# A change to a kernel

A Trainium2 kernel in Tile. Each change is traced through the code before it is run; then its result is given, and at the end why.

## The inputs

From the reference program:

~~~python
D_MODEL = 2048
BATCH = 1
SEQ = 256
DEPTH = 2
CHUNK = 64
Q_BLOCK = 128
N_MIXERS = 2
CONV_WIDTH = 31
N_HEADS = 16
QK_NOPE_DIM = 128
QK_ROPE_DIM = 64
V_HEAD_DIM = 128
Q_LORA_RANK = 512
KV_LORA_RANK = 512
D_FF = 4 * D_MODEL
ROPE_THETA = 10000.0
NORM_EPS = 1e-6
LN_EPS = 1e-5
N_CONV_LAYERS = (DEPTH + 1) // 2
N_MLA_LAYERS = DEPTH // 2
kernel_name = "hybrid_conformer_conv_mla_sqrelu_trunk"
_drawn_inputs = setup_inputs
def setup_inputs(seed: int = 0) -> dict:
    key = jax.random.key(seed)
    ks = iter(jax.random.split(key, 32))
    f32 = jnp.float32
    def dense(shape, fan_in):
        return jax.random.normal(next(ks), shape, f32) * (fan_in ** -0.5)
    def gain(shape):
        return 1.0 + 0.02 * jax.random.normal(next(ks), shape, f32)
    def bias(shape):
        return 0.02 * jax.random.normal(next(ks), shape, f32)
    Nc, Nm, D = N_CONV_LAYERS, N_MLA_LAYERS, D_MODEL
    x = jax.random.normal(next(ks), (BATCH, SEQ, D), f32)
    positions = jnp.broadcast_to(jnp.arange(SEQ, dtype=jnp.int32)[None, :], (BATCH, SEQ))
    return {
        "x": x,
        "positions": positions,
        "norm_mixer_g": gain((DEPTH, D)),
        "norm_mlp_g": gain((DEPTH, D)),
        "conv_w_pw1": dense((Nc, D, 2 * D), D),
        "conv_b_pw1": bias((Nc, 2 * D)),
        "conv_w_dw": dense((Nc, CONV_WIDTH, D), CONV_WIDTH),
        "conv_b_dw": bias((Nc, D)),
        "conv_ln_g": gain((Nc, D)),
        "conv_ln_b": bias((Nc, D)),
        "conv_w_pw2": dense((Nc, D, D), D),
        "conv_b_pw2": bias((Nc, D)),
        "mla_w_in": dense((Nm, D, Q_LORA_RANK + KV_LORA_RANK + QK_ROPE_DIM), D),
        "mla_q_norm_g": gain((Nm, Q_LORA_RANK)),
        "mla_kv_norm_g": gain((Nm, KV_LORA_RANK)),
        "mla_w_q_up": dense((Nm, Q_LORA_RANK, N_HEADS * (QK_NOPE_DIM + QK_ROPE_DIM)), Q_LORA_RANK),
        "mla_w_kv_up": dense((Nm, KV_LORA_RANK, N_HEADS * (QK_NOPE_DIM + V_HEAD_DIM)), KV_LORA_RANK),
        "mla_w_o": dense((Nm, N_HEADS * V_HEAD_DIM, D), N_HEADS * V_HEAD_DIM),
        "mlp_w1": dense((DEPTH, D, D_FF), D),
        "mlp_w2": dense((DEPTH, D_FF, D), D_FF),
        "final_norm_g": gain((D,)),
    }
def setup_inputs(seed=0):
    import zlib
    import numpy as np
    out = dict(_drawn_inputs(seed))
    spreads = {}
    factors = {'norm_mixer_g': 4.019,
     'conv_b_pw1': 4.105,
     'conv_ln_g': 3.94,
     'conv_ln_b': 4.626,
     'conv_b_pw2': 2.671,
     'mla_q_norm_g': 8.0,
     'mla_kv_norm_g': 8.0,
     'final_norm_g': 2.905}
    for name, (base, spread) in spreads.items():
        noise = np.random.default_rng([zlib.crc32(name.encode()), seed]).standard_normal(out[name].shape)
        drawn = base * np.exp(spread * noise) if base else spread * noise
        out[name] = __import__('jax').numpy.asarray(drawn.astype(out[name].dtype))
    for name, factor in factors.items():
        out[name] = (out[name] * factor).astype(out[name].dtype)
    return out
~~~

## The kernel

This version passes the check below. Parts that the changes do not touch are left out, as marked.

~~~python
import math
from contextlib import ExitStack
from fractions import Fraction
import concourse.bass as bass
import concourse.tile as tile
from concourse import mybir
from concourse._compat import with_exitstack
from concourse.masks import make_identity
F32 = mybir.dt.float32
F32R = mybir.dt.float32r
BF16 = mybir.dt.bfloat16
I32 = mybir.dt.int32
AF = mybir.ActivationFunctionType
ALU = mybir.AluOpType
AX = mybir.AxisListType
P = 128
D = 2048
KC = D // P
T = 2
S = T * P
FF = 4 * D
NB = 512
NNB = D // NB
W = 31
PAD = W - 1
H = 16
DN = 128
DR = 64
DV = 128
QR = 512
KR = 512
CHUNK = 64
HALVES = 2
PAD_CONST = 24
PAD_SMALL = 32
PAD_RIGHT = 48
PAD_KV = 8
PAD_O = 56
WB = 6
LOOK = WB // 2 - 1
LAST_PE = 22
SIDE = 2
LAST_SIDE = (3, 6, 4)
JOIN = 14
LEAD = 7
REST = (16, 18, 22)
LAST_REST = (20, 17, 0)
FILL_AT = (5, 15)
SEVENS = ((1, 3, 5, 7, 9, 11, 13),) * 3 + ((0, 2, 4, 6, 8, 10, 12),)
N_WARM = 14
N_WARM_LN = (8, 26, 14)
EPS = 1e-6
LN_EPS = 1e-5
SCALE = (DN + DR) ** -0.5
NEG = -1.0e30
TWO_PI = 2.0 * math.pi
def two_pi_parts(n, bits=6):
    rest = Fraction("6.283185307179586476925286766559005768394338798750")
    parts, lsb = [], Fraction(1, 8)
    for _ in range(n):
        q = (rest // lsb) * lsb
        parts.append(float(q))
        rest -= q
        lsb /= 1 << bits
    return parts
PI_PARTS = two_pi_parts(9)
@with_exitstack
def trunk_kernel(
    ctx: ExitStack,
    tc: tile.TileContext,
    x: bass.AP,
# ... lines 72 to 93 left out
):
    nc = tc.nc
    PSUM = bass.MemoryType.PSUM
    const = ctx.enter_context(tc.tile_pool(name="const", bufs=1))
    main = ctx.enter_context(tc.tile_pool(name="main", bufs=1))
    wpool = ctx.enter_context(tc.tile_pool(name="wpool", bufs=2))
    small = ctx.enter_context(tc.tile_pool(name="small", bufs=2))
    psum, psum_cx = {}, [ExitStack()]
    def repool(name, **banks):
        psum_cx[0].close()
        psum_cx[0] = ExitStack()
        psum.clear()
        for kind, n in banks.items():
            psum[kind] = psum_cx[0].enter_context(tc.tile_pool(name=kind + name, bufs=n, space=PSUM, reuse_waits="tile"))
    ctx.callback(lambda: psum_cx[0].close())
    const.tile([P, PAD_CONST], F32, name="pad_const")
    small.tile([P, PAD_SMALL], F32, tag="pad_small", name="pad_small", bufs=1)
    edge = ctx.enter_context(tc.tile_pool(name="edge", bufs=1, side="right"))
    pad_right = edge.tile([P, PAD_RIGHT], F32, name="pad_right")
    nc.gpsimd.memset(pad_right, 0.0)
    uid = [0]
    def nm(s):
        uid[0] += 1
        return f"{s}_{uid[0]}"
    def acc_tile():
        return psum["acc"].tile([P, NB], F32, tag="acc", name=nm("acc"))
    def tr_tile():
        return psum["tr"].tile([P, NB], F32, tag="tr", name=nm("tr")) if "tr" in psum else acc_tile()
    def load(srcs, nj):
        raw = wpool.tile([P, nj, sum(src.shape[-1] for src in srcs)], F32, tag="raw", name=nm("raw"), bufs=3)
        at = 0
        for src in srcs:
            nc.sync.dma_start(raw[:, :, at : at + src.shape[-1]], src)
            at += src.shape[-1]
        return raw
    def split_half(raw, h, eng):
        _, nj, cols = raw.shape
        js = slice(h * nj // 2, (h + 1) * nj // 2)
        hi = wpool.tile([P, nj // 2, cols], F32R, tag="hi", name=nm("hi"), bufs=WB)
        lo = wpool.tile([P, nj // 2, cols], F32R, tag="lo", name=nm("lo"), bufs=WB)
        nc.scalar.activation(hi, raw[:, js, :], AF.Copy)
        eng.tensor_tensor(lo, raw[:, js, :], hi.bitcast(F32), op=ALU.subtract)
        return hi, lo
    def split(raw, eng):
        half = raw.shape[1] // 2
        parts = [split_half(raw, h, eng) for h in range(2)]
        def at_j(j):
            hi, lo = parts[j // half]
            return hi[:, j % half, :], lo[:, j % half, :]
        return at_j
    def load_split(srcs, nj):
        return split(load(srcs, nj), nc.vector)
    def rows(w, k0, nk, c0, n):
        return w[k0 * P : (k0 + nk) * P, c0 : c0 + n].rearrange(
            "(j p) n -> p j n", p=P
        )
    def mm3(ps, sh, sl, mh, ml, start, stop):
        nc.tensor.matmul(ps, sh, mh, start=start, stop=False)
        nc.tensor.matmul(ps, sl, mh, start=False, stop=False)
        nc.tensor.matmul(ps, sh, ml, start=False, stop=stop)
    def hi_part(ps, hi, scale=1.0):
        nc.scalar.activation(hi, ps, AF.Copy, scale=scale)
    def lo_part(ps, hi, lo, scale=None):
        if scale is None:
            nc.vector.tensor_tensor(lo, ps, hi.bitcast(F32), op=ALU.subtract)
        else:
            nc.vector.scalar_tensor_tensor(
                out=lo, in0=ps, scalar=scale, in1=hi.bitcast(F32), op0=ALU.mult, op1=ALU.subtract
            )
    def rsqrt(ms, n, eps, name):
        v = small.tile([P, n], F32, tag=f"v{name}", name=nm("v"))
        y = small.tile([P, n], F32, tag=f"y{name}", name=nm("y"))
        t = small.tile([P, n], F32, tag=f"t{name}", name=nm("t"))
        nc.vector.tensor_scalar(v, ms, scalar1=eps, scalar2=None, op0=ALU.add)
        nc.scalar.activation(t, v, AF.Sqrt)
        nc.vector.reciprocal(y, t)
        nc.vector.scalar_tensor_tensor(out=t, in0=y, scalar=-0.5, in1=y, op0=ALU.mult, op1=ALU.mult)
        nc.vector.tensor_tensor(t, t, v, op=ALU.mult)
        nc.vector.scalar_tensor_tensor(out=y, in0=t, scalar=1.5, in1=y, op0=ALU.add, op1=ALU.mult)
        return y
    def warm(fn):
        w = small.tile([P, 1], F32, tag="warm", name=nm("warm"))
        nc.scalar.activation(w, ident[:, 0:1], fn)
    def keep_warm(src, n):
        pt = acc_tile()
        for i in range(n):
            nc.tensor.transpose(pt[:, i % 4 * P : (i % 4 + 1) * P], src, ident)
    def rms_rstd(ssq, n_parts, dim, name):
        ms = small.tile([P, T], F32, tag=f"ms{name}", name=nm("ms"))
        if n_parts > 1:
            nc.vector.tensor_reduce(ms, ssq, axis=AX.X, op=ALU.add)
            nc.vector.tensor_scalar(ms, ms, scalar1=1.0 / dim, scalar2=None, op0=ALU.mult)
        else:
            nc.vector.tensor_scalar(ms, ssq[:, :, 0], scalar1=1.0 / dim, scalar2=None, op0=ALU.mult)
        return rsqrt(ms, T, EPS, name)
    def to_T(src, k0, hi, lo, gain, pt=None):
# ... lines 190 to 197 left out
        ps = [pt[:, j * S : (j + 1) * S] for j in range(2)]
# ... lines 199 to 203 left out
    xs = main.tile([P, T, D], F32, name="xs")
# ... lines 205 to 212 left out
    ident = const.tile([P, P], F32, name="ident")
    make_identity(nc, ident)
    def stage_rows(pool, srcs, queue):
        stage = pool.tile([P, P], F32, tag="stage", name=nm("stage"), bufs=6)
        at = 0
        for v, r in srcs:
            queue.dma_start(stage[at : at + r, :], v.rearrange("a (c p) -> (a c) p", p=P))
            at += r
        return stage
    def turn(dst, stage):
        n = dst.shape[-1]
        pt = tr_tile()
        nc.tensor.transpose(pt[:, :n], stage[:n, :], ident[:n, :n])
        nc.vector.tensor_copy(dst, pt[:, :n])
    n_vecs, n_vecs2 = (sum(r for _, r in v) for v in (vec_rows, vec_rows2))
    vecs = const.tile([P, n_vecs], F32, name="vecs")
    vecs2 = const.tile([P, n_vecs2], F32, name="vecs2")
# ... lines 230 to 234 left out
    def right_pool(name, bufs):
        xt_cx[0].close()
        xt_cx[0] = ExitStack()
        return xt_cx[0].enter_context(tc.tile_pool(name=name, bufs=bufs, side="right", reuse_waits="tile"))
    ctx.callback(lambda: xt_cx[0].close())
    def open_xt(name):
        pool = right_pool(name, 1)
        xt[:] = [
            pool.tile([P, KC // NNB, 2 * S], F32R, name=nm("xt")) for _ in range(NNB)
        ]
# ... lines 245 to 248 left out
    scratch = main.tile([P, NB], F32, name="scratch")
    xh_kt = lambda k, t: xh(k)[:, t * P : (t + 1) * P]
    xl_kt = lambda k, t: xl(k)[:, t * P : (t + 1) * P]
    def residual_stage(last, gain, r_scale=None):
        ssq = small.tile([P, T, NNB], F32, tag="ssq", name=nm("ssq")) if last else None
        def add(n, ps, t):
            sl = slice(n * NB, (n + 1) * NB)
            if r_scale is None:
                nc.vector.tensor_tensor(xs[:, t, sl], ps[t], xs[:, t, sl], op=ALU.add)
            else:
                nc.vector.scalar_tensor_tensor(
                    out=xs[:, t, sl], in0=ps[t], scalar=r_scale[:, t : t + 1], in1=xs[:, t, sl],
                    op0=ALU.mult, op1=ALU.add,
                )
        def prepare(n, only=None):
            sl = slice(n * NB, (n + 1) * NB)
            if last:
                if gain is not None:
                    for j in range(2):
                        to_T(xs, 4 * n + 2 * j, xh, xl, gain)
                for t in range(T) if only is None else [only]:
                    nc.scalar.activation(scratch, xs[:, t, sl], AF.Square, accum_out=ssq[:, t, n : n + 1])
        return ssq, add, prepare
    def product_A(w, k_lo, nk, hi, lo, add, prepare, blocks=range(NNB), due=(), finish=None, before=None):
        due = list(due)
        for n in blocks:
# ... lines 275 to 277 left out
            def products(u, t):
                for j in range(4):
                    k = 4 * u + j
                    mm3(ps[t], hi(k, t), lo(k, t), *wjs[u](j), k == 0, k == nk - 1)
            for u in range(nk // 4):
                wjs.append(load_split([rows(w, k_lo + 4 * u, 4, n * NB, NB)], 4))
                if u < nk // 4 - n_end:
                    for j in range(4):
                        k = 4 * u + j
                        for t in range(T):
                            mm3(ps[t], hi(k, t), lo(k, t), *wjs[u](j), k == 0, k == nk - 1)
                while due:
                    prepare(due.pop(0))
                if u == 0 and n_end:
                    before()
# ... lines 293 to 299 left out
            else:
                for t in range(T):
                    add(n, ps, t)
                due.append(n)
        while due:
            prepare(due.pop(0))
    NPAIR = FF // P // HALVES // 2
    N_SEVEN = len(SEVENS[0])
    A11, A22, A12, S3, S1, S2, S4 = range(7)
    class Unit:
        def __init__(self, src, nj, chunks):
            self.src, self.nj, self.chunks = src, nj, chunks
    class Chunk:
        def __init__(self, prep, run, after=(), now=None, flush=False):
            self.prep, self.run, self.after, self.now, self.flush = prep, run, after, now, flush
    def hi_lo(n):
        return [wpool.tile([P, n, NB], F32R, tag=c, name=nm(c), bufs=WB) for c in ("hi", "lo")]
    def split_into(parts, src):
        nc.scalar.activation(parts[0], src, AF.Copy)
        nc.vector.tensor_tensor(parts[1], src, parts[0].bitcast(F32), op=ALU.subtract)
    def stream(units, todo):
        raws, parts, late = {}, {}, []
        def start(u):
            if u < len(units):
                raws[u] = load([units[u].src], units[u].nj)
        chunks = [(u, c) for u, unit in enumerate(units) for c in range(len(unit.chunks))]
        done = [0]
        def prep():
            n = done[0]
            if n == len(chunks):
                return
            done[0] += 1
            u, c = chunks[n]
            held = late[:]
            late.clear()
            if units[u].chunks[c].flush:
                while held:
                    held.pop(0)()
            more = units[u].chunks[c].prep(raws[u], parts.setdefault(u, {}))
            if more is not None:
                late.append(more)
            for fn in held:
                fn()
            if c == units[u].last_read:
                start(u + 3)
        for u in range(3):
            start(u)
        for n, (u, c) in enumerate(chunks):
            while done[0] < min(n + WB, len(chunks)):
                prep()
                if todo:
                    todo.pop(0)()
            if done[0] == len(chunks):
                while late:
                    late.pop(0)()
                for fn in todo[: 2 if n < len(chunks) - 1 else None]:
                    todo.remove(fn)
                    fn()
            chunk = units[u].chunks[c]
            chunk.run(parts[u])
            if chunk.now is not None:
                chunk.now()
            todo += chunk.after
        while todo:
            todo.pop(0)()
    def mlp(layer, ssq, next_gain, finish=None, before=None, last_w1=None):
        w1, w2 = mlp_w1[layer], mlp_w2[layer]
        units, nkh = [], FF // P // HALVES
        r2 = small.tile([P, T], F32, tag="r2", name=nm("r2"))
        made_stage, pre = [], []
        def up_unit(hs, c0, u, ps, after):
            def chunk(h):
                def prep(raw, parts):
                    parts[h] = hi_lo(2)
                    split_into(parts[h], raw[:, 2 * h : 2 * h + 2, :])
                def run(parts):
                    if not ps:
                        ps.extend(acc_tile() for _ in range(4))
                    wh, wl = parts.pop(h)
                    for j in range(2):
                        k = 4 * u + 2 * h + j
                        for b in range(4):
                            bs = slice(b * P, (b + 1) * P)
                            nc.tensor.matmul(ps[b], wh[:, j, bs], xhl(k), start=k == 0, stop=False)
                            nc.tensor.matmul(ps[b][:, :S], wl[:, j, bs], xh(k), start=False, stop=k == KC - 1)
                return Chunk(prep, run, after if h == 1 else [])
            unit = Unit(rows(w1, 4 * u, 4, c0, NB), 4, [chunk(h) for h in range(2)])
            unit.last_read = 1
            return unit
        def up_steps(mp, hs, sevens, p, ps, b2):
            held = {}
            def square():
                v = mp.tile([P, 2, S], F32, tag="v", name=nm("v"), bufs=2)
                for b in range(2):
                    nc.scalar.activation(v[:, b, :], ps[2 * b2 + b][:, S:], AF.Copy)
                for b in range(2):
                    nc.vector.tensor_tensor(v[:, b, :], ps[2 * b2 + b][:, :S], v[:, b, :], op=ALU.add)
                if p in sevens:
                    f = mp.tile([P, 8, P], F32, tag="W", name=nm("W"), bufs=1)
                    nc.vector.scalar_tensor_tensor(
                        out=f[:, 0:4, :].rearrange("p (b t) n -> p b (t n)", b=2), in0=v, scalar=0.0, in1=v,
                        op0=ALU.max, op1=ALU.mult,
                    )
                    nc.gpsimd.tensor_tensor(
                        f[:, 4:6, :], f[:, 0:1, :].broadcast_to([P, 2, P]), f[:, 1:3, :], op=ALU.subtract
                    )
                    nc.gpsimd.tensor_tensor(f[:, 6, :], f[:, 1, :], f[:, 5, :], op=ALU.subtract)
                    nc.gpsimd.tensor_tensor(f[:, 7, :], f[:, 3, :], f[:, 6, :], op=ALU.subtract)
                    held["src"], shape, tag, n = f[:, 1:8, :], [P, 7, P], "s", N_SEVEN
                else:
                    nc.vector.scalar_tensor_tensor(out=v, in0=v, scalar=0.0, in1=v, op0=ALU.max, op1=ALU.mult)
                    held["src"], shape, tag, n = v, [P, 2, S], "g", NPAIR - N_SEVEN
                held["hl"] = [mp.tile(shape, F32R, tag=tag + c, name=nm(tag + c), bufs=n) for c in "hl"]
            def part():
                hs[p] = held["hl"]
                split_into(hs[p], held["src"])
            return square, part
        def down_units(mp, hs, sevens, hf, n2):
            last_seven = max(sevens)
            last = hf == HALVES - 1
            if last and not made_stage:
                made_stage.append(residual_stage(True, next_gain, r2))
            nssq, _, prepare = made_stage[0] if last else (None, None, None)
            na, nb = 2 * n2, 2 * n2 + 1
            banks, seen = {}, set()
            outs = {(1, nb): "P2", (1, na): "Q3", (0, nb): "P4", (0, na): "Q0"}
            tail = last and n2 == NNB // 2 - 1 and finish is not None
            kept = []
            def xs_add(n, src, t):
                sl = slice(n * NB, (n + 1) * NB)
                nc.vector.scalar_tensor_tensor(
                    out=xs[:, t, sl], in0=src, scalar=r2[:, t : t + 1], in1=xs[:, t, sl], op0=ALU.mult, op1=ALU.add
                )
            def mm(name, sh, sl, mh, ml, stop):
                if name not in banks:
                    banks[name] = acc_tile()
                mm3(banks[name], sh, sl, mh, ml, name not in seen, stop)
                seen.add(name)
            def plain(p, k, part, n, t):
                gh, gl = (a[:, k, t * P : (t + 1) * P] for a in hs[p])
                bs = n - na
                mm(outs[t, n], gh, gl, part[0][:, bs, :], part[1][:, bs, :], p == NPAIR - 1 and k == 1)
            def early():
                s1, s5 = (mp.tile([P, NB], F32, tag="v", name=nm("v"), bufs=2) for _ in range(2))
                uv = mp.tile([P, 2, NB], F32, tag="W", name=nm("W"), bufs=1)
                u, v = uv[:, 0, :], uv[:, 1, :]
                def first():
                    nc.scalar.activation(s1, banks["P1"], AF.Copy)
                    nc.scalar.activation(s5, banks["Q5"], AF.Copy)
                    nc.vector.tensor_tensor(u, s1, banks["Q6"], op=ALU.subtract)
                    nc.vector.tensor_tensor(v, u, banks["Q7"], op=ALU.subtract)
                def second():
                    xs_add(nb, s1, 1)
                    xs_add(nb, v, 0)
                    nc.gpsimd.tensor_tensor(u, s5, u, op=ALU.subtract)
                    nc.gpsimd.tensor_tensor(v, s5, v, op=ALU.subtract)
                def third():
                    xs_add(na, u, 1)
                    xs_add(na, v, 0)
                return [first, second, third]
            def end():
                for t, n in ((0, nb), (1, nb), (1, na), (0, na)):
                    xs_add(n, banks[outs[t, n]], t)
                if last:
                    pre.extend((prepare, n) for n in (na, nb))
            def finale():
                before(nssq)
                for t in range(T):
                    for n in (nb, na):
                        for p, parts in kept:
                            for k in range(2):
                                plain(p, k, parts[k], n, t)
                        xs_add(n, banks[outs[t, n]], t)
                        prepare(n, t)
                    finish(nssq, t)
            def next_prepare():
                if pre:
                    fn, n = pre.pop(0)
                    fn(n)
            def plain_unit(p):
                def chunk(k):
                    def prep(raw, parts):
                        parts[k] = hi_lo(2)
                        split_into(parts[k], raw[:, k, :].rearrange("p (b n) -> p b n", b=2))
                    def run(parts):
                        if tail and p > last_seven:
                            if k == 0:
                                kept.append((p, parts))
                            if p == NPAIR - 1 and k == 1:
                                finale()
                            return
                        for t in range(T):
                            for n in (na, nb):
                                plain(p, k, parts[k], n, t)
                    after = []
                    if p == NPAIR - 2 and last and n2 == NNB // 2 - 1:
                        after = [next_prepare]
                    if k == 1 and p == NPAIR - 1 and not tail:
                        return Chunk(prep, run, now=end)
                    return Chunk(prep, run, after)
                return [chunk(k) for k in range(2)], 1
            def seven_unit(p):
                x, tt = [], []
                gh_gl = lambda f: (a[:, f, :] for a in hs[p])
                def run(names):
                    def fn(parts):
                        for name, f, key, i in names:
                            part = parts[key]
                            mm(name, *gh_gl(f), part[0][:, i, :], part[1][:, i, :],
                               p == last_seven and name in ("P1", "Q5", "Q6", "Q7"))
                    return fn
                def one(raw, parts):
                    x.append(raw.rearrange("p j (b n) -> p (j b) n", b=2))
                    tt.append(mp.tile([P, 2, NB], F32, tag="T", name=nm("T"), bufs=1))
                    parts["one"] = hi_lo(1)
                    nc.vector.tensor_tensor(
                        tt[0], x[0][:, 0:1, :].broadcast_to([P, 2, NB]), x[0][:, 1:3, :], op=ALU.add
                    )
                    split_into(parts["one"], x[0][:, 1:2, :])
                def two(raw, parts):
                    parts["two"] = hi_lo(2)
                    split_into(parts["two"], x[0][:, 2:4, :])
                def t13(raw, parts):
                    parts["t13"] = hi_lo(2)
                    split_into(parts["t13"], tt[0])
                    for i in range(2):
                        nc.vector.tensor_tensor(tt[0][:, i, :], tt[0][:, 0, :], x[0][:, 2 + i, :], op=ALU.add)
                def t24(raw, parts):
                    parts["t24"] = hi_lo(2)
                    return lambda: split_into(parts["t24"], tt[0])
                return [
                    Chunk(one, run([("P1", A11, "one", 0)]), flush=True),
                    Chunk(two, run([("Q3", S4, "two", 0), ("P2", A12, "two", 1)])),
                    Chunk(t13, run([("Q5", S1, "t13", 0), ("Q7", S3, "t13", 1)])),
                    Chunk(
                        t24, run([("Q6", S2, "t24", 0), ("P4", A22, "t24", 1)]),
                        now=todo_early if p == last_seven else None,
                    ),
                ], 2
            def todo_early():
                first, *others = early()
                first()
                todo[:0] = others
            made = []
            for p in range(NPAIR):
                chunks, last_read = seven_unit(p) if p in sevens else plain_unit(p)
                unit = Unit(rows(w2, hf * nkh + 2 * p, 2, na * NB, 2 * NB), 2, chunks)
                unit.last_read = last_read
                made.append(unit)
            return made
        with ExitStack() as cx:
            mp = cx.enter_context(tc.tile_pool(name=f"mp{layer}", bufs=1, reuse_waits="tile"))
            todo = []
            def norm():
                r = rms_rstd(ssq, NNB, D, "n")
                nc.vector.tensor_tensor(r2, r, r, op=ALU.mult)
            for hf in range(HALVES):
                hs, sevens = {}, SEVENS[2 * layer + hf]
                for g in range(nkh // 4):
                    ps = []
                    for u in range(KC // 4):
                        after = []
                        if u == KC // 4 - 1:
                            (sa, pa), (sb, pb) = (up_steps(mp, hs, sevens, 2 * g + b2, ps, b2) for b2 in range(2))
                            after = [sa, sb, pa, pb]
                            if g == nkh // 4 - 1 and hf == 0:
                                after.append(norm)
                            if g == nkh // 4 - 1 and hf == HALVES - 1 and last_w1 is not None:
                                after.append(last_w1)
                        units.append(up_unit(hs, (hf * nkh + 4 * g) * P, u, ps, after))
                for n2 in range(NNB // 2):
                    units += down_units(mp, hs, sevens, hf, n2)
            with tc.manual_schedule():
                stream(units, todo)
            return made_stage[0][0], [lambda fn=fn, n=n: fn(n) for fn, n in pre]
    with ExitStack() as cx:
        cv = cx.enter_context(tc.tile_pool(name="cv", bufs=1, reuse_waits="tile"))
        cv2 = cx.enter_context(tc.tile_pool(name="cv2", bufs=2, reuse_waits="tile"))
# ... lines 578 to 581 left out
        NW = W * KC // 4
        w_dw = cv.tile([P, W * KC], F32, name="w_dw")
        vecs_rows = stage_rows(cv, vec_rows, nc.scalar)
        xn = cv.tile([P, T, D], F32, tag="tok", name="xn")
        b2 = cv.tile([P, D], F32, name="b2")
        cn = cv.tile([P, T, D], F32, tag="tok", name="cn")
        sh = cv.tile([P, KC, S], F32R, name="sh")
        sl_ = cv.tile([P, KC, S], F32R, name="sl_")
        stats = cv.tile([P, T, KC // 2, 6], F32, name="stats")
        UC = 2
        NU = UC * KC
        raws, wjs = {}, {}
        def conv_load(n):
            if n < NU:
                c, k = n // UC, n % UC * 8
                raws[n] = load(
                    [rows(conv_w_pw1[0], k, 8, c * P, P), rows(conv_w_pw1[0], k, 8, D + c * P, P)], 8
                )
            elif n < NU + KC // 2:
                raws[n] = load([rows(conv_w_pw2[0], 2 * (n - NU), 2, 0, 2 * NB)], 2)
        def conv_half(n, h):
            if n < NU + KC // 2:
                wjs[n, h] = split_half(raws[n], h, nc.gpsimd if 0 < n + h and (n, h) < (NU + 1, 1) else nc.vector)
        def conv_split(n):
            conv_half(n, 0)
            conv_half(n, 1)
        def conv_w(n, j):
            half = raws[n].shape[1] // 2
            hi, lo = wjs[n, j // half]
            return hi[:, j % half, :], lo[:, j % half, :]
        def conv_mm(c, k0, nk=4):
            for k in range(k0, k0 + nk):
                wh, wl = conv_w(UC * c + k // 8, k % 8)
                for b in range(2):
                    bs = slice(b * P, (b + 1) * P)
                    o = pss[c][b][:, :S]
                    nc.tensor.matmul(o, wh[:, bs], xh(k), start=k == 0, stop=False)
                    nc.tensor.matmul(o, wh[:, bs], xl(k), start=False, stop=False)
                    nc.tensor.matmul(o, wl[:, bs], xh(k), start=False, stop=k == KC - 1)
# ... lines 621 to 624 left out
        def sum_tile():
            return psum["sum"].tile([P, NB], F32, tag="sum", name=nm("sum"))
        def ca_part(c):
            if c // 2 not in cas:
                cas[c // 2] = cv2.tile([P, 2 * S], F32, tag="ca", name=nm("ca"))
            return cas[c // 2][:, c % 2 * S : (c % 2 + 1) * S]
        def glu(c):
            ub = ubs[c] = cv2.tile([P, PAD + S], F32, tag="ub", name=nm("ub"), bufs=3)
            (nc.vector if c == KC - 1 else nc.gpsimd).memset(ub[:, 0:PAD], 0.0)
            sg = cv2.tile([P, S], F32, tag="sg", name=nm("sg"), bufs=1)
# ... lines 635 to 640 left out
            else:
                vb = cv2.tile([P, S], F32, tag="vb", name=nm("vb"), bufs=1)
                nc.scalar.activation(vb, va[:, :S], AF.Identity, bias=b_pw1[:, c : c + 1])
                nc.gpsimd.tensor_tensor(ub[:, PAD:], vb, sg, op=ALU.mult)
        def product(c, w):
            pr = cv2.tile([P, S], F32, tag="tp", name=nm("tp"), bufs=sum(LAST_SIDE))
            nc.scalar.activation(pr, ubs[c][:, w : w + S], AF.Copy, scale=tap(c, w))
            return pr
        def diag(c, w):
            dg = cv2.tile([P, P], F32, tag="dg", name=nm("dg"), bufs=LAST_PE)
            nc.scalar.activation(dg, ident, AF.Copy, scale=tap(c, w))
            return dg
        dgs, last_sum, turns = [], [], {}
        def last_products(w0, w1):
            for w in range(w0, w1):
                nc.tensor.matmul(
                    last_sum[0], dgs[w], ubs[KC - 1][:, w : w + S], start=w == 0, stop=w == LAST_PE - 1
                )
# ... lines 659 to 676 left out
        def side_sum(c):
            ps = sides[c]
            step = 1
            while step < len(ps):
                for i in range(0, len(ps) - step, 2 * step):
                    nc.gpsimd.tensor_tensor(ps[i], ps[i], ps[i + step], op=ALU.add)
                step *= 2
        def dve_tap(c):
# ... lines 685 to 695 left out
            if not left[c]:
                if c == KC - 1:
                    half = cv2.tile([P, S], F32, tag="half", name=nm("half"), bufs=1)
# ... lines 699 to 729 left out
        def to_tokens(c):
            if c % 2 == 0:
                cts[c // 2] = acc_tile() if c == KC - 2 else tr_tile()
            ct = cts[c // 2]
            for t in range(T):
                q = 2 * t + c % 2
                nc.tensor.transpose(
                    ct[:, q * P : (q + 1) * P], ca_part(c)[:, t * P : (t + 1) * P], ident
                )
        def ln_stats(c):
            fill = []
            if c % 2 == 1:
                ct = cts[c // 2]
                for t in range(T):
                    fill.append(
                        lambda t=t: nc.vector.bn_stats(stats[:, t, c // 2, :], ct[:, t * S : (t + 1) * S])
                    )
                fill.append(lambda: nc.scalar.activation(
                    cn[:, :, (c - 1) * P : (c + 1) * P], ct.rearrange("p (t n) -> p t n", t=T), AF.Copy
                ))
            return fill
# ... lines 751 to 753 left out
        for i in range(4):
            w_rows.append(cv.tile([P, P], F32, tag="stage", name=nm("stage"), bufs=6))
# ... lines 756 to 760 left out
        with tc.manual_schedule():
            warm(AF.Sqrt)
            xst = cv.tile([P, NNB, 6], F32, name="xst")
            xsq = cv.tile([P, 2], F32, name="xsq")
            xmv = cv.tile([P, 2], F32, name="xmv")
            ms0 = cv.tile([P, T], F32, name="ms0")
# ... lines 767 to 780 left out
            def norm0(n):
                for t in range(T):
                    nc.vector.tensor_scalar(
                        xn[:, t, n * NB : (n + 1) * NB], xs[:, t, n * NB : (n + 1) * NB],
                        scalar1=r0[:, t : t + 1], scalar2=None, op0=ALU.mult,
                    )
            def turn0(n):
                for j in range(2):
                    pt = acc_tile() if n == 2 else sum_tile() if n == 1 or j == 1 else None
                    to_T(xn, 4 * n + 2 * j, xh, xl, g_mix[0], pt)
# ... lines 791 to 854 left out
            mv = small.tile([P, T, 2], F32, tag="mv", name=nm("mv"))
# ... lines 856 to 861 left out
            def ln_norm(jj):
                ks = slice(2 * jj * P, (2 * jj + 2) * P)
                for t in range(T):
                    nc.vector.tensor_scalar(
                        cn[:, t, ks], cn[:, t, ks], scalar1=mv[:, t, 0:1], scalar2=rl[:, t : t + 1],
                        op0=ALU.subtract, op1=ALU.mult,
                    )
# ... lines 869 to 888 left out
            NP = KC // 2
# ... lines 890 to 918 left out
    HR = DR // 2
    with tc.tile_pool(name="rt", bufs=1, reuse_waits="tile") as rt:
        pos_i = rt.tile([P, T], I32, name="pos_i")
        nc.scalar.dma_start(pos_i, positions[0].rearrange("(t p) -> p t", p=P))
        pos = rt.tile([P, T], F32, name="pos")
        nc.vector.tensor_copy(pos, pos_i)
        fr = rt.tile([P, HR], F32, name="fr")
        nc.scalar.dma_start(fr, inv_freq[0:1, :].partition_broadcast(P))
        an = rt.tile([P, T, HR], F32, name="an")
        for t in range(T):
            nc.vector.tensor_scalar(an[:, t, :], fr, scalar1=pos[:, t : t + 1], scalar2=None, op0=ALU.mult)
        MAGIC = 1.5 * 2.0**23
        BIG = 2048.0
        k1 = rt.tile([P, T, HR], F32, name="k1")
        k2 = rt.tile([P, T, HR], F32, name="k2")
        an2 = rt.tile([P, T, HR], F32, name="an2")
        def turns(dst, src, unit):
            nc.vector.tensor_scalar(
                dst, src, scalar1=1.0 / (TWO_PI * unit), scalar2=MAGIC, op0=ALU.mult, op1=ALU.add
            )
            nc.vector.tensor_scalar(dst, dst, scalar1=MAGIC, scalar2=unit, op0=ALU.subtract, op1=ALU.mult)
        def off(dst, src, k, i):
            nc.vector.scalar_tensor_tensor(
                out=dst, in0=k, scalar=-PI_PARTS[i], in1=src, op0=ALU.mult, op1=ALU.add
            )
# ... lines 944 to 963 left out
        sin = const.tile([P, T, HR], F32, name="sin")
        cos = const.tile([P, T, HR], F32, name="cos")
# ... lines 966 to 970 left out
    with ExitStack() as cx:
        at = cx.enter_context(tc.tile_pool(name="at", bufs=1, reuse_waits="tile"))
        at2 = cx.enter_context(tc.tile_pool(name="at2", bufs=2, reuse_waits="tile"))
        def rope(dst, src, t, nh, eng):
            a, b = src[:, :, 0:HR], src[:, :, HR:DR]
            cb = cos[:, t : t + 1, :].broadcast_to([P, nh, HR])
            sb = sin[:, t : t + 1, :].broadcast_to([P, nh, HR])
            m = [at2.tile([P, 4, HR], F32, tag=f"m{i}", name=nm("m"), bufs=1)[:, :nh, :] for i in range(4)]
            eng.tensor_tensor(m[0], a, cb, op=ALU.mult)
            eng.tensor_tensor(m[1], b, sb, op=ALU.mult)
            eng.tensor_tensor(m[2], b, cb, op=ALU.mult)
            eng.tensor_tensor(m[3], a, sb, op=ALU.mult)
            eng.tensor_tensor(dst[:, :, 0:HR], m[0], m[1], op=ALU.subtract)
            eng.tensor_tensor(dst[:, :, HR:DR], m[2], m[3], op=ALU.add)
        HG = 4
        NG = H // HG
        DQ = DN + DR
        NKV = (KR + DR) // 2
        NJ = 4
        wq4 = mla_w_q_up[0].rearrange("(j p) (h n) -> p j h n", p=P, n=DQ)
        units, pieces = [], {}
        def unit(key, srcs, shape):
            pieces[key] = len(units)
            units.append((srcs, shape))
# ... lines 995 to 998 left out
        def kv_unit(g, i):
            unit(("kvu", g, i), [rows(mla_w_kv_up[0], 0, NJ, (g * HG + 2 * i) * (DN + DV), 2 * (DN + DV))],
                 [P, NJ, 2 * (DN + DV)])
        def q_units(g):
            hs = slice(g * HG, (g + 1) * HG)
            qn = ("qn", g), [wq4[:, j : j + 1, hs, :DN] for j in range(NJ)], [P, NJ, HG * DN]
            qp = ("qp", g), [wq4[:, j : j + 1, hs, DN:] for j in range(NJ)], [P, NJ, HG * DR]
            for u in (qn, qp) if g == 1 else (qp, qn):
                unit(*u)
# ... lines 1008 to 1019 left out
        def u_load(n):
            if n < len(units):
                srcs, shape = units[n]
                raw = raws[n] = wpool.tile(shape, F32, tag="raw", name=nm("raw"), bufs=3)
                for i, src in enumerate(srcs):
                    dst = raw if len(srcs) == 1 else raw[:, i : i + 1, :]
                    if len(src.shape) == 4:
                        dst = dst.rearrange("p j (h n) -> p j h n", h=src.shape[2])
                    nc.sync.dma_start(dst, src)
        def u_split(n, h):
            if n < len(units):
                parts[n, h] = split_half(raws[n], h, nc.vector)
        def w_at(key, j):
            n = pieces[key]
            half = units[n][1][1] // 2
            hi, lo = parts[n, j // half]
            return hi[:, j % half, :], lo[:, j % half, :]
        def start_unit(key, h):
            n = pieces[key]
            pending.append((n + LOOK, h))
        pending = []
        def prefetch(n=9):
            while pending and n > 0:
                n -= 1
                u, h = pending.pop(0)
                u_split(u, h)
                if h == 1:
                    u_load(u + 3)
        pad_kv = at.tile([P, PAD_KV], F32, name="pad_kv")
        nc.gpsimd.memset(pad_kv, 0.0)
        kvh = at.tile([P, KR // P, S], F32R, name="kvh")
        kvl = at.tile([P, KR // P, S], F32R, name="kvl")
        qh = at.tile([P, QR // P, S], F32R, name="qh")
        ql = at.tile([P, QR // P, S], F32R, name="ql")
        kpA = at.tile([P, S], F32R, name="kpA")
        kpB = at.tile([P, S], F32R, name="kpB")
        qpB = [at.tile([P, HG, S], F32R, name=f"qpB{i}") for i in range(2)]
# ... lines 1057 to 1067 left out
        pad_o = at.tile([P, PAD_O], F32, name="pad_o")
        nc.gpsimd.memset(pad_o, 0.0)
        oh = at.tile([P, H, S], F32R, name="oh")
        ol = at.tile([P, H, S], F32R, name="ol")
        kvh_k, kvl_k, qh_k, ql_k = (lambda k, a=a: a[:, k, :] for a in (kvh, kvl, qh, ql))
        def squares(src, dim):
            sq = small.tile([P, T, 1], F32, tag="sq", name=nm("sq"))
            for t in range(T):
                nc.scalar.activation(scratch, src[:, t, :dim], AF.Square, accum_out=sq[:, t, :])
            return sq
        def normed(src, dim, sq):
            rr = rms_rstd(sq, 1, dim, "m")
            for t in range(T):
                nc.vector.tensor_scalar(
                    src[:, t, :dim], src[:, t, :dim], scalar1=rr[:, t : t + 1], scalar2=None, op0=ALU.mult
                )
        gp = []
        kTs, vvs, qTs, qps, qpAs = {}, {}, {}, {}, {}
        def parts_tile(tag):
            return [gp[0].tile([P, HG, S], F32R, tag=tag + c, name=nm(tag + c)) for c in "hl"]
        def in_parts(o, parts, i):
            hi_part(o, parts[0][:, i, :])
            lo_part(o, parts[0][:, i, :], parts[1][:, i, :])
        def kv_piece(g, i, c):
            key = ("kvu", g, i)
            if i == 0 and c == 0:
                kTs[g] = parts_tile("kT")
                vvs[g] = gp[0].tile([P, T, HG * DV], F32, tag="vv", name=nm("vv"))
# ... lines 1096 to 1129 left out
        def qp_piece(g, t):
# ... lines 1131 to 1139 left out
            qp = at2.tile([P, HG, DR], F32, tag="qp", name=nm("qp"))
            rope(qp, qr, t, HG, nc.gpsimd)
            hl = qps[g, t] = at2.tile([P, HG, 2, DR], F32R, tag="qhl", name=nm("qhl"))
            later.append([4 if g == 0 else 3, lambda: qp_parts(qp, hl)])
        later = []
        def piece(work):
            due = list(later)
            work()
            for e in due:
                e[0] -= 1
                if e[0] == 0:
                    later.remove(e)
                    e[1]()
        def qp_parts(qp, hl):
            hi_part(qp, hl[:, :, 0, :])
            nc.gpsimd.tensor_tensor(hl[:, :, 1, :], qp, hl[:, :, 0, :].bitcast(F32), op=ALU.subtract)
        def qp_turn(g, m):
# ... lines 1157 to 1164 left out
            if m == 0:
                qpAs[g] = gp[0].tile([P, HG, S], F32R, tag="qpA", name=nm("qpA"))
# ... lines 1167 to 1170 left out
        def kv_work(g):
            return [lambda i=i, c=c: kv_piece(g, i, c) for i in range(HG // 2) for c in range(4)]
        def q_work(g):
            qn = [lambda i=i: qn_piece(g, i) for i in range(HG)]
            qp = [lambda t=t: qp_piece(g, t) for t in range(T)]
            return qn + qp if g == 1 else qp + qn
        def group_work(g):
            kv = kv_work(g)
            return q_work(g) + kv
        sides = [(0, 0, P), (1, P, S)]
        scs, prs, zss, pTs = {}, {}, {}, {}
        def scores(h):
            g, i = divmod(h, HG)
            ss = scs[h] = acc_tile()
            mx = at2.tile([P, T], F32, tag="mx", name=nm("mx"))
            zs = zss[h] = at2.tile([P, T], F32, tag="zs", name=nm("zs"))
            pr = prs[h] = at2.tile([P, 3 * P], F32, tag="pr", name=nm("pr"))
# ... lines 1188 to 1202 left out
        def weights(h):
            pr, zs = prs[h], zss.pop(h)
            nc.vector.reciprocal(zs, zs)
            for t, at_, n in sides:
                q = pr[:, at_ : at_ + n]
                nc.vector.tensor_scalar(q, q, scalar1=zs[:, t : t + 1], scalar2=None, op0=ALU.mult)
        def weights_turn(h):
            pr = prs.pop(h)
            pt = tr_tile()
            for b in range(3):
                nc.tensor.transpose(pt[:, b * P : (b + 1) * P], pr[:, b * P : (b + 1) * P], ident)
            pT = pTs[h] = gp[0].tile([P, 3 * P], F32, tag="pT", name=nm("pT"))
            nc.scalar.activation(pT, pt[:, : 3 * P], AF.Copy)
        def values(h):
            g, i = divmod(h, HG)
            pT = pTs.pop(h)
            vs = slice(i * DV, (i + 1) * DV)
            o = acc_tile()[:, :S]
            nc.tensor.matmul(o, vvs[g][:, 0, vs], pT[:, :S], start=True, stop=False)
            nc.tensor.matmul(o[:, P:], vvs[g][:, 1, vs], pT[:, S:], start=False, stop=True)
            hi_part(o, oh[:, h, :])
            lo_part(o, oh[:, h, :], ol[:, h, :])
# ... lines 1225 to 1227 left out
        def o_piece(k):
            m, j = divmod(k, 2)
            if k == 0:
                ps_o.extend([[acc_tile() for _ in range(T)] for _ in range(2)])
            start_unit(("o", m), j)
            wh, wl = w_at(("o", m), j)
            for b in range(2):
                bs = slice(b * NB, (b + 1) * NB)
                for t in range(T):
                    mm3(ps_o[b][t], oh_kt(k, t), ol_kt(k, t), wh[:, bs], wl[:, bs], k == 0, k == H - 1)
        with tc.manual_schedule():
# ... lines 1239 to 1244 left out
            ckv = at.tile([P, T, KR + DR], F32, tag="cx", name="ckv")
# ... lines 1246 to 1265 left out
            for k in range(KC):
# ... lines 1267 to 1275 left out
                if k == 3:
                    normed(ckv, KR, sq)
                    kps = []
                    for t in range(T):
                        kp = at2.tile([P, 1, DR], F32, tag="kp", name=nm("kp"), bufs=1)
                        rope(kp, ckv[:, t : t + 1, KR:], t, 1, nc.vector)
                        hhl = at2.tile([P, 3, DR], F32R, tag="hhl", name=nm("hhl"))
# ... lines 1283 to 1297 left out
            cq = at.tile([P, T, QR], F32, tag="cx", name="cq")
# ... lines 1299 to 1365 left out
    def load_gain():
        fp = right_pool("fin", 1)
        fin["g"] = gf = fp.tile([P, D], F32, name="gf")
        nc.scalar.dma_start(gf, final_norm_g.rearrange("(a n) -> a n", a=1).partition_broadcast(P))
    def gained(t, n):
        sl = slice(n * NB, (n + 1) * NB)
        nc.vector.tensor_tensor(xs[:, t, sl], xs[:, t, sl], fin["g"][:, sl], op=ALU.mult)
    def finish(ssq, t):
        v = small.tile([P, 1], F32, tag="msf", name=nm("ms"))
        w = small.tile([P, 1], F32, tag="wsf", name=nm("ws"))
        y = small.tile([P, 1], F32, tag="ysf", name=nm("ys"))
        q = small.tile([P, 1], F32, tag="qsf", name=nm("qs"))
# ... lines 1378 to 1398 left out
    def before(ssq):
        for t in range(T):
            m = small.tile([P, 1], F32, tag="msp", name=nm("msp"))
            nc.vector.tensor_reduce(m, ssq[:, t, : NNB // 2], axis=AX.X, op=ALU.add)
            nc.vector.tensor_scalar(m, m, scalar1=1.0 / D, scalar2=EPS, op0=ALU.mult, op1=ALU.add)
            part.append(m)
            for n in range(NNB // 2):
                gained(t, n)
    mlp(1, ssq, None, finish, before, load_gain)
_INS = [
# ... lines 1409 to 1412 left out
def kernel(**inputs):
# ... lines 1414 to 1420 left out
    for name, a in given.items():
        arrays[f"in_{name}"] = a
        args.append(nc.dram_tensor(f"in_{name}", a.shape, mybir.dt.from_np(a.dtype), kind="ExternalInput").ap())
    args.append(nc.dram_tensor("out_0", (1, S, D), F32, kind="ExternalOutput").ap())
# ... lines 1425 to 1429 left out
~~~

## The check

Each version is built for the chip and then run in the instruction-level simulator with its race detector on. The run must end, and the outputs must be finite and agree with the reference within bounds. A version can fail by a data race, a semaphore race, a deadlock, NaN or inf, wrong values, a read of memory that it has not written, or a refusal by the build. The simulator fills memory that was never written with NaN and refuses most reads of bytes that still belong to an earlier tile. Tile gives a tile its slot at its first write; tiles of one tag take their slots in the order in which the code first writes them, while other ready work may be reordered; a deadlock over slots is found when the kernel is built.

## Change 1, to the kernel above

~~~diff
--- before.py
+++ after.py
@@ -46,7 +46,7 @@
 REST = (16, 18, 22)
 LAST_REST = (20, 17, 0)
 FILL_AT = (5, 15)
-SEVENS = ((1, 3, 5, 7, 9, 11, 13),) * 3 + ((0, 2, 4, 6, 8, 10, 12),)
+SEVENS = (tuple(range(0, 16, 2)), tuple(range(0, 14, 2)))
 N_WARM = 14
 N_WARM_LN = (8, 26, 14)
 EPS = 1e-6
@@ -304,7 +304,6 @@
         while due:
             prepare(due.pop(0))
     NPAIR = FF // P // HALVES // 2
-    N_SEVEN = len(SEVENS[0])
     A11, A22, A12, S3, S1, S2, S4 = range(7)
     class Unit:
         def __init__(self, src, nj, chunks):
@@ -333,8 +332,10 @@
             held = late[:]
             late.clear()
             if units[u].chunks[c].flush:
-                while held:
-                    held.pop(0)()
+                for fn in held + todo:
+                    fn()
+                held.clear()
+                todo.clear()
             more = units[u].chunks[c].prep(raws[u], parts.setdefault(u, {}))
             if more is not None:
                 late.append(more)
@@ -346,9 +347,9 @@
             start(u)
         for n, (u, c) in enumerate(chunks):
             while done[0] < min(n + WB, len(chunks)):
-                prep()
                 if todo:
                     todo.pop(0)()
+                prep()
             if done[0] == len(chunks):
                 while late:
                     late.pop(0)()
@@ -386,10 +387,16 @@
             unit = Unit(rows(w1, 4 * u, 4, c0, NB), 4, [chunk(h) for h in range(2)])
             unit.last_read = 1
             return unit
-        def up_steps(mp, hs, sevens, p, ps, b2):
+        def up_steps(mp, hs, sevens, p, ps, b2, vs):
             held = {}
             def square():
-                v = mp.tile([P, 2, S], F32, tag="v", name=nm("v"), bufs=2)
+                if p == 0:
+                    hp_cx[0].close()
+                    hp_cx[0] = ExitStack()
+                    hp[:] = [hp_cx[0].enter_context(tc.tile_pool(name=nm("hp"), bufs=1, reuse_waits="tile"))]
+                if b2 == 0:
+                    vs.append(mp.tile([P, 4, S], F32, tag="V", name=nm("v"), bufs=1))
+                v = vs[0][:, 2 * b2 : 2 * b2 + 2, :]
                 for b in range(2):
                     nc.scalar.activation(v[:, b, :], ps[2 * b2 + b][:, S:], AF.Copy)
                 for b in range(2):
@@ -405,11 +412,11 @@
                     )
                     nc.gpsimd.tensor_tensor(f[:, 6, :], f[:, 1, :], f[:, 5, :], op=ALU.subtract)
                     nc.gpsimd.tensor_tensor(f[:, 7, :], f[:, 3, :], f[:, 6, :], op=ALU.subtract)
-                    held["src"], shape, tag, n = f[:, 1:8, :], [P, 7, P], "s", N_SEVEN
+                    held["src"], shape, tag, n = f[:, 1:8, :], [P, 7, P], "s", len(sevens)
                 else:
                     nc.vector.scalar_tensor_tensor(out=v, in0=v, scalar=0.0, in1=v, op0=ALU.max, op1=ALU.mult)
-                    held["src"], shape, tag, n = v, [P, 2, S], "g", NPAIR - N_SEVEN
-                held["hl"] = [mp.tile(shape, F32R, tag=tag + c, name=nm(tag + c), bufs=n) for c in "hl"]
+                    held["src"], shape, tag, n = v, [P, 2, S], "g", NPAIR - len(sevens)
+                held["hl"] = [hp[0].tile(shape, F32R, tag=tag + c, name=nm(tag + c), bufs=n) for c in "hl"]
             def part():
                 hs[p] = held["hl"]
                 split_into(hs[p], held["src"])
@@ -440,19 +447,19 @@
                 bs = n - na
                 mm(outs[t, n], gh, gl, part[0][:, bs, :], part[1][:, bs, :], p == NPAIR - 1 and k == 1)
             def early():
-                s1, s5 = (mp.tile([P, NB], F32, tag="v", name=nm("v"), bufs=2) for _ in range(2))
+                s = scratch
                 uv = mp.tile([P, 2, NB], F32, tag="W", name=nm("W"), bufs=1)
                 u, v = uv[:, 0, :], uv[:, 1, :]
                 def first():
-                    nc.scalar.activation(s1, banks["P1"], AF.Copy)
-                    nc.scalar.activation(s5, banks["Q5"], AF.Copy)
-                    nc.vector.tensor_tensor(u, s1, banks["Q6"], op=ALU.subtract)
+                    nc.scalar.activation(s, banks["P1"], AF.Copy)
+                    nc.vector.tensor_tensor(u, s, banks["Q6"], op=ALU.subtract)
                     nc.vector.tensor_tensor(v, u, banks["Q7"], op=ALU.subtract)
+                    xs_add(nb, s, 1)
+                    nc.scalar.activation(s, banks["Q5"], AF.Copy)
                 def second():
-                    xs_add(nb, s1, 1)
                     xs_add(nb, v, 0)
-                    nc.gpsimd.tensor_tensor(u, s5, u, op=ALU.subtract)
-                    nc.gpsimd.tensor_tensor(v, s5, v, op=ALU.subtract)
+                    nc.vector.tensor_tensor(u, s, u, op=ALU.subtract)
+                    nc.vector.tensor_tensor(v, s, v, op=ALU.subtract)
                 def third():
                     xs_add(na, u, 1)
                     xs_add(na, v, 0)
@@ -510,7 +517,7 @@
                     return fn
                 def one(raw, parts):
                     x.append(raw.rearrange("p j (b n) -> p (j b) n", b=2))
-                    tt.append(mp.tile([P, 2, NB], F32, tag="T", name=nm("T"), bufs=1))
+                    tt.append(mp.tile([P, 2, NB], F32, tag="V", name=nm("T"), bufs=1))
                     parts["one"] = hi_lo(1)
                     nc.vector.tensor_tensor(
                         tt[0], x[0][:, 0:1, :].broadcast_to([P, 2, NB]), x[0][:, 1:3, :], op=ALU.add
@@ -549,19 +556,20 @@
             return made
         with ExitStack() as cx:
             mp = cx.enter_context(tc.tile_pool(name=f"mp{layer}", bufs=1, reuse_waits="tile"))
-            todo = []
+            todo, hp, hp_cx = [], [], [ExitStack()]
+            cx.callback(lambda: hp_cx[0].close())
             def norm():
                 r = rms_rstd(ssq, NNB, D, "n")
                 nc.vector.tensor_tensor(r2, r, r, op=ALU.mult)
             for hf in range(HALVES):
-                hs, sevens = {}, SEVENS[2 * layer + hf]
+                hs, sevens = {}, SEVENS[hf]
                 for g in range(nkh // 4):
                     ps = []
                     for u in range(KC // 4):
-                        after = []
+                        after, vs = [], []
                         if u == KC // 4 - 1:
-                            (sa, pa), (sb, pb) = (up_steps(mp, hs, sevens, 2 * g + b2, ps, b2) for b2 in range(2))
-                            after = [sa, sb, pa, pb]
+                            (sa, pa), (sb, pb) = (up_steps(mp, hs, sevens, 2 * g + b2, ps, b2, vs) for b2 in range(2))
+                            after = [sa, pa, sb, pb]
                             if g == nkh // 4 - 1 and hf == 0:
                                 after.append(norm)
                             if g == nkh // 4 - 1 and hf == HALVES - 1 and last_w1 is not None:
~~~

### Trace

1. Diff in order.
 - `SEVENS` becomes two tuples, 8 even pairs for half 0 and 7 for half 1, and `N_SEVEN` goes.
 - `prep` with `flush` now runs `held + todo` and clears both. `stream` pops one `todo` entry before `prep()` instead of after.
 - `square` closes and reopens a pool `hp` at p == 0. The two v tiles (2 × 2 KiB) become one [P,4,S] tile, tag "V", bufs=1. The `s`/`g` tiles move to `hp[0]` with counts from `len(sevens)`.
 - `early` uses `scratch` in place of s1 and s5, and `second` moves from GpSimd to VectorE.
 - T takes tag "V".
 - `SEVENS[hf]` is used for both layers, `after` is `[sa, pa, sb, pb]`, and `hp_cx` is closed by a callback.

2. Counts. NPAIR = 8192/128/2/2 = 16. Half 0 has 8 `s` pairs and 8 `g` pairs; half 1 has 7 and 9. Each pair is first written once per half, so bufs = 8/8 and 7/9 match the tiles made. The only printed uses of `N_SEVEN` are replaced.

3. Space per partition. An `s` pair is 2 × 3584 = 7168 bytes and a `g` pair 2 × 2048 = 4096.
 - Before: 7·7168 + 9·4096 + 2·2048 (v) + 4096 (W) + 4096 (T) = 99328.
 - After, half 0: 8·7168 + 8·4096 + 4096 (V) + 4096 (W) = 98304. Half 1 needs 95232.
 The peak falls by 1 KiB, provided the two `hp` pools do not coexist; `hp_cx[0].close()` precedes the new pool.

4. Does closing `hp` cut off half 0's `hs`? Once `part` has filled it, `hs` is read only in `run` closures (`plain`, `gh_gl`). Half 1's p == 0 `square` enters `todo` after the run of its group 0, u = 3, h = 1, which follows every down chunk of half 0. All those matmuls are already issued, and `reuse_waits="tile"` makes the new tiles wait for them. At exit the callback was registered after `mp`, so `hp` closes first. `load_gain` reopens a pool on the right side, so it does not disturb the left nesting.

5. Can `mp` gain tags after `hp` opens above it? At the first `square`, `mp` is still empty. Printed code already has this form: `small` gets tags such as "msf" after later pools open, and `const` gets `sin` after `wpool`. Both pools can therefore grow after another opens.

6. Tag "V", one slot: can a V and a T overlap in issue order? Let F be the first down chunk of a half. With WB = 6, chunk n+5 is prepared at iteration n.
 - Group 6's steps enter `todo` after run F-9 and pop at F-8 (sa), F-7 (pa), F-6 (sb), F-5 (pb). The pop now comes before `prep`, so at F-5 pb is issued and then `one` of p = 0 writes T.
 - T's chunks are prepared at F-5 to F-2. The deferred t24 split is issued in the prep at F-1.
 - Run F-1 then appends group 7's steps, and sa writes V at F.
 Every reader of T is issued before that V write.

7. Next T: p = 0 gives four chunks and p = 1 two, so p = 2's `one` is chunk F+6, prepared at F+1. There pa pops, then `flush` issues sb, pb and `norm` (half 0) or `load_gain` (half 1 of layer 1), and only then is T written. The slot passes T, V, T with all earlier accessors issued. Middle trips (p = 4 on) have two plain preps between sevens, and the first issues the held split. From half 0's n2 = 0 to n2 = 1, p = 15 lies between p = 14 and p = 0. That closes the slot deadlock.

8. Tag "W", one slot. Only even p is a seven, so f is written once per group, in sa, and read through pa. Group 7's pa is issued at F+1. `early` first writes `uv` much later, and `third` is issued within two iterations; the next W is a later `early` or a new group's sa.

9. Is V fully written before reading? sa writes `vs[0][:, 0:2]`, both b, and sb writes `[:, 2:4]`; each reads only its half. `vs` is fresh per u and shared by both steps. `split_into` of an odd p reads its own half before the next V.

10. PSUM at F. Group 7 holds four acc tiles until sa and sb. Run F takes P1, run F+1 takes Q3 and P2, run F+2 takes Q5 and Q7. sa is issued at F and sb at F+1, so even the later sb is ahead of the fifth bank. The bank count is on an unprinted line, but the seven-plus-Q0 set is eight as before.

11. `early` with one buffer. `first`: s = P1, u = s − Q6, v = u − Q7, xs += r2·s, then s = Q5. `second`: u = s − u, v = s − v. These are the old values; the second write of s is ordered after the `xs_add` read by tile tracking. Each subtraction from PSUM has one PSUM input, and the new VectorE operands all lie in SBUF starting at partition 0, so the different-quadrant hang in the Trainium skill's VectorE page does not arise.

12. Can `prepare`, which writes `scratch` with Square, come between `first` and `second`? In half 1, n2 = 1, let E be p = 12's t24 chunk. `todo[:0] = others` puts `second` at the front, and it pops at E+1. `next_prepare` is appended only after p = 14's runs at E+3 and E+4. `finale`'s prepares come at E+6. For n2 = 0, `pre` is filled only by `end`, later still. No overwrite occurs.

13. Layer 0's `prepare` calls `to_T`, which may take acc banks before `end`. `first` at p = 12 has already copied out P1, Q5, Q6 and Q7, so four banks are free; this is earlier than the former p = 13. `to_T`'s body is partly left out.

14. Accumulation ends: P1, Q5, Q6 and Q7 stop at `last_seven`; the other four stop at p = 15, k = 1, plain in both halves. Q0 starts at p = 1 through `seen`. `r2` comes from `norm`, issued at F+1, before `first`. Layer 1's tail keeps p = 13 to 15, six chunks, equal to WB with no prep left.

15. Weighing: no place fails on the printed lines. The riskiest new access is the shared "V" slot between T and the squares; the pop before `prep()` and the `held + todo` flush close it. The pool reopening is the residual doubt, and one extra seven pair should alter rounding only slightly. The forecast is a pass.

Verdict before the run: it passes the check (chance of passing: 86 in 100).

### Result

The version passed the check.

## Why change 1 passed

A near version deadlocked:

~~~text
DeadlockException: Deadlock detected!
Tile T_744_5480 (needed by I-5483, InstTensorTensor from kernel.py::515) is waiting for a slot of tag 'W' of pool 'mp0' (bufs=1); all of that tag's slots are held by W_734_5455.
Tile raw_755_5516 (needed by I-5517, InstDMACopy from kernel.py::126) is waiting for a slot of tag 'raw' of pool 'wpool' (bufs=3); all of that tag's slots are held by raw_720_5324, raw_728_5392, raw_739_5466.
If the tiles on a line above must be live at the same time, raise bufs= for their tag or give some of them another tag.
  line 1425, in kernel: with tile.TileContext(nc) as tc:
~~~

From that version to this one (the hunks that bear on the fault; 4 others are left out):

~~~diff
--- before.py
+++ after.py
@@ -334,6 +333,8 @@
             late.clear()
             if units[u].chunks[c].flush:
-                while held:
-                    held.pop(0)()
+                for fn in held + todo:
+                    fn()
+                held.clear()
+                todo.clear()
             more = units[u].chunks[c].prep(raws[u], parts.setdefault(u, {}))
             if more is not None:
@@ -387,8 +388,14 @@
             unit.last_read = 1
             return unit
-        def up_steps(mp, hs, sevens, p, ps, b2):
+        def up_steps(mp, hs, sevens, p, ps, b2, vs):
             held = {}
             def square():
-                v = mp.tile([P, 2, S], F32, tag="v", name=nm("v"), bufs=2)
+                if p == 0:
+                    hp_cx[0].close()
+                    hp_cx[0] = ExitStack()
+                    hp[:] = [hp_cx[0].enter_context(tc.tile_pool(name=nm("hp"), bufs=1, reuse_waits="tile"))]
+                if b2 == 0:
+                    vs.append(mp.tile([P, 4, S], F32, tag="V", name=nm("v"), bufs=1))
+                v = vs[0][:, 2 * b2 : 2 * b2 + 2, :]
                 for b in range(2):
                     nc.scalar.activation(v[:, b, :], ps[2 * b2 + b][:, S:], AF.Copy)
@@ -511,5 +518,5 @@
                 def one(raw, parts):
                     x.append(raw.rearrange("p j (b n) -> p (j b) n", b=2))
-                    tt.append(mp.tile([P, 2, NB], F32, tag="W", name=nm("T"), bufs=1))
+                    tt.append(mp.tile([P, 2, NB], F32, tag="V", name=nm("T"), bufs=1))
                     parts["one"] = hi_lo(1)
                     nc.vector.tensor_tensor(
@@ -550,17 +557,18 @@
         with ExitStack() as cx:
             mp = cx.enter_context(tc.tile_pool(name=f"mp{layer}", bufs=1, reuse_waits="tile"))
-            todo = []
+            todo, hp, hp_cx = [], [], [ExitStack()]
+            cx.callback(lambda: hp_cx[0].close())
             def norm():
                 r = rms_rstd(ssq, NNB, D, "n")
                 nc.vector.tensor_tensor(r2, r, r, op=ALU.mult)
             for hf in range(HALVES):
-                hs, sevens = {}, SEVENS[2 * layer + hf]
+                hs, sevens = {}, SEVENS[hf]
                 for g in range(nkh // 4):
                     ps = []
                     for u in range(KC // 4):
-                        after = []
+                        after, vs = [], []
                         if u == KC // 4 - 1:
-                            (sa, pa), (sb, pb) = (up_steps(mp, hs, sevens, 2 * g + b2, ps, b2) for b2 in range(2))
-                            after = [sa, sb, pa, pb]
+                            (sa, pa), (sb, pb) = (up_steps(mp, hs, sevens, 2 * g + b2, ps, b2, vs) for b2 in range(2))
+                            after = [sa, pa, sb, pb]
                             if g == nkh // 4 - 1 and hf == 0:
                                 after.append(norm)
~~~

The riskiest place is the switch from group 7's squares to p = 2's `one`, at six chunks of look-ahead. The rule, given by the check's description and the message, is that a one-slot tag passes on only when every access to the earlier tile can complete. An access issued behind the waiting write on the same engine, whose order `manual_schedule` fixes here, never does.

In the near version, T had tag "W" and `after = [sa, sb, pa, pb]`. With F the first down chunk, `sa` runs at F, taking v_733, W_734 and two `s` tiles. The prep of F+5 then makes 737, 738 and raw_739, and run F makes acc 740. At F+1 `sb` takes 741 to 743, and `one` of p = 2 asks for T_744. `pa`, which reads W_734, is still in `todo`, and the flush ran only `held`. These numbers match the message. raw_755 waits because p = 2's raw cannot be released.

Here T shares "V" with the squares, so the same wait would arise: at F+1 only `pa` has popped, while `sb` and `pb` still use V. `for fn in held + todo:` issues them before `one` writes T. Sharing "V" with the squares but keeping the old flush of `held` alone would not suffice (not run).

On a chip. No chip run of this version is shown, and a pass in the simulator leaves that open.

The trace in hindsight. The forecast was right. Step 7 decided it: at F+1 `pa` pops, the flush issues `sb`, `pb` and `norm`, and only then is T written. Recounted, one detail is false: step 8's f "once per group" does not hold for group 7 of half 1, where p = 14 is not in `sevens`. There f is not written and `pa` reads V instead, still popped at F+1 before T is written, so the verdict does not change. The byte totals 99328, 98304 and 95232 hold, as do the F-8 to F-5 pops, the bank order and E+1 to E+6.

Step 5 rested on an inference about pools growing after another opens, step 10 on an unprinted bank count and step 13 on `to_T`, partly left out. The pass settles these doubts for the build and the simulator, along with the reopening of `hp`.

To carry over. When a one-slot tag is shared between deferred steps and a look-ahead prep, list what is still queued at the prep's first write, and check that every remaining reader or writer of the old tile is issued before it.
